# A change to a kernel

A Trainium2 kernel in raw Bass. Each change is traced through the code before it is run; then its result is given, and at the end why.

## The inputs

From the reference program:

~~~python
D_MODEL = 1024
BATCH = 1
SEQ = 512
DEPTH = 2
N_EVEN = (DEPTH + 1) // 2
N_ODD = DEPTH // 2
POOL_WINDOWS = (2, 4, 8, 16)
POOL_GROUPS = 4
POOL_WIDTH = D_MODEL // 2
POOL_GDIM = POOL_WIDTH // POOL_GROUPS
SGU_GROUPS = 4
SGU_WIDTH = D_MODEL // 2
SGU_GDIM = SGU_WIDTH // SGU_GROUPS
SGU_CHUNK = 128
EVEN_IN = POOL_WIDTH + 2 * SGU_WIDTH
EVEN_MIX = POOL_WIDTH + SGU_WIDTH
NSA_HEADS = 8
NSA_KV_GROUPS = 2
NSA_HPG = NSA_HEADS // NSA_KV_GROUPS
NSA_HEAD_DIM = 64
NSA_WIDTH = NSA_HEADS * NSA_HEAD_DIM
NSA_KV_WIDTH = NSA_KV_GROUPS * NSA_HEAD_DIM
CMP_BLOCK = 32
CMP_STRIDE = 16
CMP_HIDDEN = 128
SEL_BLOCK = 64
SEL_TOPK = 16
WINDOW = 512
Q_BLOCK = 128
FORCE_SCORE = 1.0e4
ROPE_THETA = 500000.0
ROPE_DIM = NSA_HEAD_DIM // 4
RET_HEADS = 4
RET_HEAD_DIM = 128
RET_WIDTH = RET_HEADS * RET_HEAD_DIM
RET_CHUNK = 128
RET_THETA = 10000.0
ODD_IN = NSA_WIDTH + 6 * NSA_KV_WIDTH + 3 * NSA_HEADS + 4 * RET_WIDTH
ODD_MIX = NSA_WIDTH + RET_WIDTH
NEG_INF = -1.0e30
SEG = 128
def setup_inputs(seed=0):
    out = dict(first_inputs(seed))
    for name, value in second_inputs(seed + 1).items():
        if name != "x":
            out[name + "_2"] = value
    return out
def setup_inputs(seed=0):
    import zlib
    import numpy as np
    out = dict(_drawn_inputs(seed))
    spreads = {}
    factors = {'ev_sgu_ln_b': 4.5,
     'od_cmp_k_pos': 8.0,
     'attn_norm_2': 3.878,
     'out_norm_dil_2': 5.611,
     'out_norm_fox_2': 5.974,
     'ffn_norm_2': 7.216,
     'b_router_group_2': 8.0,
     'b_router_expert_2': 8.0,
     'final_norm_2': 2.728}
    for name, (base, spread) in spreads.items():
        noise = np.random.default_rng([zlib.crc32(name.encode()), seed]).standard_normal(out[name].shape)
        drawn = base * np.exp(spread * noise) if base else spread * noise
        out[name] = __import__('jax').numpy.asarray(drawn.astype(out[name].dtype))
    for name, factor in factors.items():
        out[name] = (out[name] * factor).astype(out[name].dtype)
    return out
~~~

## The kernel

This version passes the check below. Parts that the changes do not touch are left out, as marked.

~~~python
import numpy as np
from contextlib import ExitStack
import concourse.bass as bass
from concourse import mybir
fp32 = mybir.dt.float32
fp32r = mybir.dt.float32r
bf16 = mybir.dt.bfloat16
i32 = mybir.dt.int32
ALU = mybir.AluOpType
ACT = mybir.ActivationFunctionType
AX = mybir.AxisListType
P = 128
D = 1024
T = 512
MT = T // P
KT = D // P
# ... lines 17 to 21 left out
DH = 64
NH = 8
# ... lines 24 to 35 left out
QC, KC_, VC_, KS_, VS_, KW_, VW_, GT_ = 0, 512, 640, 768, 896, 1024, 1152, 1280
RQ_, RK_, RV_, RG_ = 1304, 1816, 2328, 2840
QA_, KA_, VA_, QF_, KF_, VF_, FP_ = 0, 512, 1024, 1536, 2048, 2560, 3072
TW = 640
class Chain:
    def __init__(self, eng, sem, base=0):
        self.eng, self.sem, self.n = eng, sem, base
# ... lines 43 to 47 left out
def program(nc, a, out):
    h2_dram = nc.dram_tensor("h2_rows", [T, D], fp32).ap()
    slot_dram = nc.dram_tensor("expert_rows", [NB * HB, D], fp32).ap()
    bias_dram = nc.dram_tensor("distance_bias", [NH, TW], fp32).ap()
    ctx = ExitStack()
    with ctx:
        def sb(name, shape, dt=fp32):
            return ctx.enter_context(nc.sbuf_tensor(name, shape, dt))
        def sem(name):
            return ctx.enter_context(nc.semaphore(name))
# ... lines 58 to 61 left out
        OPS_R = nc.alloc_sbuf_tensor_at("OPS_R", [P, 2 * KT, T], fp32r, offset=OPS_AT)
# ... lines 63 to 65 left out
        HTH, HTL = OPS_R[:, 0:KT], OPS_R[:, KT:2 * KT]
        BIAS = OPS[:, KT:KT + NH]
        X = sb("X", [P, MT, D])
        Y = sb("Y", [P, MT, D])
        Z = sb("Z", [P, MT * OD])
        ST_AT = -(-nc.sbuf_base // 32) * 32
        sb("st_area", [P, 2112])
        ST = nc.alloc_sbuf_tensor_at("ST", [P, 2112], fp32, offset=ST_AT)
        ST_R = nc.alloc_sbuf_tensor_at("ST_R", [P, 2112], fp32r, offset=ST_AT)
        WK = sb("WK", [P, 3072])
# ... lines 76 to 78 left out
        SIL = WK[:, 0:1536].rearrange("p (s n) -> p s n", s=3)
        RAW = WK[:, 2048:3072].rearrange("p (s n) -> p s n", s=2)
        GP = sb("GP", [P, 2, D])
        STG = sb("STG", [P, 1056])
        ident = sb("ident", [P, P])
        ones = sb("ones", [P, P])
# ... lines 85 to 89 left out
        gains = sb("gains", [P, 7, KT])
        stat = sb("stat", [P, 64])
        PB = ctx.enter_context(nc.psum_tensor("PB", [P, 8, 512], fp32))
# ... lines 93 to 99 left out
        chunks = []
# ... lines 101 to 112 left out
        def split_chunk(eng, name, n, it=0):
# ... lines 114 to 121 left out
        def split_to(eng, name, n):
            for c in range(split_done[name], min(n, len(chunks))):
                if chunks[c]["words"]:
                    split_chunk(eng, name, c)
            split_done[name] = max(n, split_done[name])
        def wait_split(eng, n, it=0):
            eng.wait_ge(s_wlo, it * 3 + chunks[n]["splits"])
        def parts(n):
            o, w = (n % 3) * WR, chunks[n]["words"]
            return RING_R[:, o + HW:o + HW + w], RING_R[:, o:o + w]
        def product(o, x, w, start, stop):
            nc.tensor.matmul(o, x[0], w[0], start=start, stop=False)
            nc.tensor.matmul(o, x[0], w[1], start=False, stop=False)
            return nc.tensor.matmul(o, x[1], w[0], start=False, stop=stop)
# ... lines 136 to 142 left out
        class Sig:
            def __init__(self, name, total):
                if name not in shared:
                    shared[name] = [sem(name), 0]
                self.sem, self.base = shared[name]
                shared[name][1] += total
            def at(self, v):
                return self.sem, v + self.base
# ... lines 151 to 164 left out
            def squares(self, act, m):
                if self.src_by_tile:
                    act.wait_ge(self.ready[0][m], 16)
                else:
                    act.wait_ge(self.ready[0], self.ready[1](m))
                for i, (c0, c1) in enumerate(self.parts):
                    nc.scalar.activation(SIL[:, 0:2, :].rearrange("p a b -> p (a b)")[:, 0:c1 - c0],
                                         self.src[:, m, c0:c1], ACT.Square,
                                         accum_out=stat[:, 8 * i + m:8 * i + m + 1]).then_inc(self.sq.sem, 1)
                    act.wait_ge(*self.sq.at(m * len(self.parts) + i + 1))
                    nc.scalar.activation(stat[:, 16 + 8 * i + m:17 + 8 * i + m], stat[:, 8 * i + m:8 * i + m + 1],
                                         ACT.Sqrt, bias=stat[:, 60:61], scale=1.0 / (c1 - c0)).then_inc(self.stats.sem, 1)
# ... lines 177 to 189 left out
            def rows_scaled(self, dve, m):
                dve.wait_ge(*self.rec.at(m + 1))
                turned = lambda x: x.rearrange("q (p k) -> q p k", k=KT)
                nc.vector.scalar_tensor_tensor(Y[:, m, :].rearrange("q (k p) -> q p k", k=KT), turned(self.src[:, m, :]),
                                               stat[:, 32 + m:33 + m], turned(self.rows), ALU.mult, ALU.mult
                                               ).then_inc(self.xn.sem, 1)
            def reciprocals(self, dve, m):
                np_ = len(self.parts)
                for i in range(np_):
                    dve.wait_ge(*self.stats.at(m * np_ + i + 1))
                    nc.vector.reciprocal(stat[:, 32 + 8 * i + m:33 + 8 * i + m],
                                         stat[:, 16 + 8 * i + m:17 + 8 * i + m]).then_inc(self.rec.sem, 1)
# ... lines 202 to 339 left out
        class Down:
# ... lines 341 to 363 left out
                def chunk_ready(j):
                    wait_split(pe, self.n0 + j)
                    if self.ffn:
                        pe.wait_ge(*self.xlo.at(j + 1))
                    else:
                        for k in (2 * j, 2 * j + 1):
                            self.ready_k(pe, self.order[k])
                def tile(j, kk, m):
                    wh, wl = [x.rearrange("p (k n) -> p k n", n=D) for x in parts(self.n0 + j)]
                    n, k = 2 * j + kk, self.order[2 * j + kk]
                    for hf in range(2):
                        c, w = slice(m * P, (m + 1) * P), slice(hf * 512, (hf + 1) * 512)
                        t = product(PB[:, 2 * m + hf, :], (HTH[:, k % KT, c], HTL[:, k % KT, c]),
                                    (wh[:, kk, w], wl[:, kk, w]), start=(n == 0), stop=(n == self.nk - 1))
                    return t
# ... lines 379 to 430 left out
            def squares(self, act, m):
                act.wait_ge(*self.mm.at(m + 1))
                nc.scalar.activation(SIL[:, 0:2, :], PB[:, 2 * m:2 * m + 2, :], ACT.Square,
                                     accum_out=stat[:, m:m + 1]).then_inc(self.sq.sem, 1)
                act.wait_ge(*self.sq.at(m + 1))
                nc.scalar.activation(stat[:, 48 + m:49 + m], stat[:, m:m + 1], ACT.Sqrt,
                                     bias=stat[:, 60:61], scale=1.0 / D).then_inc(self.st.sem, 1)
            def added(self, dve, m):
# ... lines 439 to 488 left out
            def rows_act(self, act, norm):
                self.splits(act, "act")
                for m in range(MT):
                    norm.squares(act, m)
            def rows_dve(self, dve, norm):
# ... lines 494 to 515 left out
            def ready(self):
                return self.xr.sem, lambda m: self.xr.base + m + 1
# ... lines 518 to 558 left out
                def tile(it, k):
                    n, last = self.n0 + k, isinstance(it, int) and it * 3 + k == FT - 1
                    wait_split(pe, n, it)
                    pe.wait_ge(*self.hid.at(it * 3 + (k + 1)))
                    w = [x.rearrange("p (t k n) -> p t k n", t=2, k=KT) for x in parts(n)]
                    for t in range(2):
                        for kk in range(KT):
                            x = products(k, t, kk, w, slice(0, T))
                            if last and (t, kk) == (1, 1):
                                x.then_inc(self.rows01.sem, 1)
                        x.then_inc((self.gm if t == 0 else self.um).sem, 1)
# ... lines 570 to 573 left out
                def tile(it, k):
                    act.wait_ge(*self.gm.at(it * 3 + (k + 1)))
                    act.wait_ge(*self.hid.at(it * 3 + (k + 1)))
                    nc.scalar.activation(SIL[:, k, :], PB[:, BANK[k], :], ACT.Silu).then_inc(self.sl.sem, 1)
                    split_chunk(act, "act", self.n0 + k + 2, it)
# ... lines 579 to 584 left out
                def tile(it, k):
                    split_chunk(dve, "dve", self.n0 + k + 2, it)
                    if isinstance(it, int) and it * 3 + k == FT - 1:
                        down.split_hidden(dve, "dve", 0)
                    dve.wait_ge(*self.sl.at(it * 3 + (k + 1)))
                    dve.wait_ge(*self.um.at(it * 3 + (k + 1)))
                    nc.vector.tensor_tensor(Zt[:, bass.ds(it * 3 + k, 1), :].rearrange("p a t -> p (a t)"),
                                            PB[:, BANK[k] + 1, :], SIL[:, k, :], ALU.mult).then_inc(self.hid.sem, 1)
# ... lines 593 to 597 left out
        def wait_gain(eng, r):
            eng.wait_ge(s_gain[r % 2], 16 * (r // 2 + 1))
        def load_gain(eng, r):
            src = gain_rows[r].rearrange("(a n) -> a n", a=1).to_broadcast([P, D])
# ... lines 602 to 685 left out
        def even_act(act):
            act.wait_ge(e_bn, 2 * MT)
            nc.scalar.activation(stat[:, 40:44], bnag[:, :, 1], ACT.Sqrt, bias=stat[:, 61:62], scale=1.0).then_inc(e_sd.sem, 1)
            for g in range(4):
# ... lines 690 to 693 left out
                if g >= 1:
                    act.wait_ge(*e_pm.at(g))
                    nc.scalar.activation(mixed[:, g - 1, :], PB[:, 3 + (g - 1) % 2, :], ACT.Copy,
                                         scale=pscale[:, g - 1:g]).then_inc(e_ya.sem, 1)
# ... lines 698 to 809 left out
        def angles_dve(dve, ch):
            dve.wait_ge(s_od, 16 * 11)
            ang, kk, t1 = [SIL[:, i, 0:MT * 72] for i in range(3)]
# ... lines 813 to 1011 left out
        def cmp_turn(pe, i):
# ... lines 1013 to 1018 left out
            for g in range(2):
                for m in range(MT):
                    rows = Zo[:, m, base + g * DH:base + (g + 1) * DH]
# ... lines 1022 to 1025 left out
        def cmp_blocks(i):
            dve = nc.vector
            dve.wait_ge(s_od, 16 * 11)
            for g in range(2):
                dve.wait_ge(c_t, 2 * i + g + 1)
                src = PB[:, g, 1:T]
# ... lines 1032 to 1071 left out
            def at(*calls):
                def go(pe):
                    for f, x in calls:
                        f(pe, x)
                return go
# ... lines 1077 to 1151 left out
        NSA = [(c, i, r) for c in range(4) for i in range(MT) for r in range(2)]
        NU = len(NSA)
# ... lines 1154 to 1158 left out
        Pc = WK[:, 1024:2048].rearrange("p (a n) -> p a n", a=2)
        PTc = WK[:, 2048:3072].rearrange("p (a n) -> p a n", a=2)
# ... lines 1161 to 1167 left out
        a_s = Sig("attn_scores", NU)
        a_mx = Sig("attn_max", NU)
        a_ex = Sig("attn_exp", 2 * NU)
        a_t = Sig("attn_PT_mm", 2 * NU)
        a_pa = Sig("attn_PT_head0", NU)
# ... lines 1173 to 1180 stand in the diff
            def scores(u):
                c, i, r = NSA[u]
                w = width(u)
                if u >= 2:
                    pe.wait_ge(*a_ex.at(2 * u - 2))
                for a in range(2):
                    h = slice(a * DH, (a + 1) * DH)
# ... lines 1188 to 1192 left out
            def turned(u):
                for a in range(2):
                    pe.wait_ge(*normed_at(u, a))
                    for b in range(width(u) // P):
                        t = nc.tensor.transpose(PB[:, 4 + a, b * P:(b + 1) * P], PRn[u % 2][:, a, b * P:(b + 1) * P], ident[:])
                    t.then_inc(a_t.sem, 1)
# ... lines 1199 to 1205 left out
            def values(u):
# ... lines 1207 to 1213 left out
                nb = width(u) // P
                for b in range(nb):
                    for a in range(2):
                        v0 = (VS_, VW_)[r] + a * DH
# ... lines 1218 to 1270 left out
        def nsa_act(act):
            def exps(u):
# ... lines 1273 to 1275 left out
                for a in range(2):
                    nc.scalar.activation(PRn[u % 2][:, a, 0:width(u)], PB[:, 2 * (u % 2) + a, 0:width(u)], ACT.Exp,
                                         bias=nmax[:, u % 2, a:a + 1],
                                         accum_out=nden[:, u // 2 % 4, u % 2, a:a + 1]).then_inc(a_ex.sem, 1)
            exps(0)
            for u in range(NU):
                if u + 1 < NU:
                    exps(u + 1)
                if u == 1:
                    act.wait_ge(a_cr, 2)
                    nc.scalar.activation(WK[:, 1024:2048], WK[:, 1024:2048], ACT.Exp).then_inc(a_ce, 1)
                if u in CMP_AT:
                    act.wait_ge(a_cs, CMP_AT[u] + 2)
                    nc.scalar.activation(PTc[:, CMP_AT[u], :], PB[:, 7, :], ACT.Copy).then_inc(a_cp, 1)
# ... lines 1290 to 1295 left out
                if u in SPLIT_AT:
                    split_to(act, "act", d_od.n0 + SPLIT_AT[u])
                act.wait_ge(*a_t.at(2 * u + 1))
                w = width(u)
                nc.scalar.activation(PTn[u % 2][:, 0, 0:w], PB[:, 4, 0:w], ACT.Copy).then_inc(a_pa.sem, 1)
            act.wait_ge(*a_o.at(4))
            y_high(act, 3, 7)
        def nsa_dve(dve):
            def maxima(u):
                dve.wait_ge(*a_s.at(u + 1))
                b = 2 * (u % 2)
                nc.vector.tensor_reduce(nmax[:, u % 2, :], PB[:, b:b + 2, 0:width(u)], AX.X, ALU.max, negate=True).then_inc(a_mx.sem, 1)
            def normed(u):
                dve.wait_ge(*a_ex.at(2 * u + 2))
# ... lines 1310 to 1316 stand in the diff
            cs = PB[:, 4:6, :].rearrange("p a (j n) -> p a j n", n=NQ)
            nc.vector.tensor_reduce(cmax[:], cs, AX.X, ALU.max, negate=True).then_inc(a_cr, 1)
            dve.wait_ge(a_cr, 1)
            dve.wait_ge(*t_gn.at(RH))
            nc.vector.tensor_tensor(Pc.rearrange("p a (j n) -> p a j n", n=NQ), cs,
                                    cmax[:].unsqueeze(3).to_broadcast([P, 2, 16, NQ]), ALU.add).then_inc(a_cr, 1)
            for u in range(NU):
                normed(u)
                if u + 2 < NU:
                    maxima(u + 2)
                if u == 2:
                    dve.wait_ge(a_ce, 1)
                    nc.vector.tensor_reduce(cden[:], Pc.rearrange("p a (j n) -> p a j n", n=NQ), AX.X, ALU.add).then_inc(a_cr, 1)
                    dve.wait_ge(a_cr, 3)
                    nc.vector.reciprocal(cden[:], cden[:]).then_inc(a_cr, 1)
# ... lines 1332 to 1338 left out
                if u - 1 in SPLIT_AT:
                    split_to(dve, "dve", d_od.n0 + SPLIT_AT[u - 1])
                dve.wait_ge(*a_t.at(2 * u + 2))
                w = width(u)
                nc.vector.tensor_copy(PTn[u % 2][:, 1, 0:w], PB[:, 5, 0:w]).then_inc(a_pb.sem, 1)
            y_low(dve, 3, 7)
# ... lines 1345 to 1352 stand in the diff
            g = 12 * a + 3 * c + 1 + r
            return eng.tensor_scalar(p, p, nosc[:, u % 4, a:a + 1], gate_s[:, i, g:g + 1], ALU.mult, ALU.mult)
        def nsa_pool(pool):
# ... lines 1356 to 1363 stand in the diff
                    p = Pc[:, a, :].rearrange("p (j n) -> p j n", n=NQ)
                    nc.gpsimd.tensor_tensor(p, p, cden[:, a, :].unsqueeze(2).to_broadcast([P, 16, NQ]), ALU.mult).then_inc(a_cr, 1)
# ... lines 1366 to 1369 left out
        d_od = Down("od_out", KT, a["od_w_out"][0], 2, y_ready, order=Y_SEQ, ready_m=lambda eng, m: eng.wait_ge(*y_lo.at(KT)))
        n4 = Norm("n4", X, d_od.ready(), [(0, D)], gain=3)
        f1 = GateUp("ffn1", n4, a["ffn_w_gate"][1], a["ffn_w_up"][1])
        d_f1 = Down("ffn1_down", FT, a["ffn_w_down"][1], 3, ffn=f1)
        n5 = Norm("n5", X, d_f1.ready(), [(0, D)], gain=4)
        Z2 = Z[:, 0:MT * W2].rearrange("p (m n) -> p m n", m=MT)
        Z2 = Z[:, 0:MT * W2].rearrange("p (m n) -> p m n", m=MT)
        turned_in = lambda base: [Z2[:, m, base:base + 512] for m in range(MT)]
        qk_T = [WK[:, 0:2048].rearrange("p (c t) -> p c t", c=4), turned_in(KA_), turned_in(QA_), turned_in(KF_)]
        kdT, qdT, kfT, qfT = [[t[:, c, :] for c in range(4)] if i == 0 else t for i, t in enumerate(qk_T)]
        T_SETS = [(KA_, kdT, 1.0), (QA_, qdT, 0.125), (KF_, kfT, 1.0), (QF_, qfT, 0.125)]
        PR2 = ST[:, 0:2048].rearrange("p (s a n) -> p s a n", s=2, a=2)
        PT2 = turned_in(QF_)
        PT2 = [[PT2[2 * s + a].rearrange("p (k n) -> p k n", k=4) for a in range(2)] for s in range(2)]
        JUNK = WK[:, 2048:3072]
        rb = sb("rb", [NH * 4, NH])
        bfr = sb("bfr", [NH, 1])
# ... lines 1387 to 1390 left out
        g_dr = sem("forget_dram")
        g_ck = sem("forget_table")
# ... lines 1393 to 1396 left out
        q_mm2 = sem("two_T_mm")
        q_te = {"act": sem("two_T_act"), "dve": sem("two_T_dve")}
# ... lines 1399 to 1405 stand in the diff
        p_2 = Proj("in2", n5, a["w_in_2"][0], FP_, Z2, alt, order=[1, 0, 2, 4, 3, 5], banks=4)
        def forget_split_act():
            nc.scalar.wait_ge(s_2, 16 * 3)
            nc.scalar.wait_ge(b_dr, 16)
            nc.scalar.activation(fp_h, fp_raw, ACT.Copy).then_inc(g_w, 1)
# ... lines 1411 to 1413 left out
        def forget_pe(pe):
            pe.wait_ge(g_w, 2)
            turned_wait(pe, 2)
            wh, wl = [x.rearrange("p (k n) -> p k n", k=KT) for x in (fp_h, fp_l)]
# ... lines 1418 to 1423 left out
        def turn_pe(s):
            def go(pe):
                base = T_SETS[s][0]
                p_2.wait_cols(pe, (1, 2, 4, 5)[s])
# ... lines 1428 to 1436 left out
        def turn_take(s):
            def go(eng):
                base, dst, scale = T_SETS[s]
# ... lines 1440 to 1479 left out
        def bias_dve(dve):
            dve.wait_ge(b_mm, 1)
            for k, (c0, c1) in enumerate(((0, 512), (512, TW))):
                nc.vector.tensor_tensor(brow[:, c0:c1], PB[0:NH, 4 + k, 0:c1 - c0], badd[:, c0:c1], ALU.add).then_inc(b_sb, 1)
        bias_raw = [GP[:].rearrange("p s n -> p (s n)").rearrange("p (h t) -> p h t", h=4), Y[:, :, 512:1024]]
        def load_bias(pool, half):
            src = bass.AP(bias_dram.tensor, half * 4 * TW, [[1, P], [TW, 4], [1, T]])
            pool.dma_start(bias_raw[half], src).then_inc(b_ld, 16)
        TWO = [(f, c, i) for f in range(2) for c in range(4) for i in range(MT)]
        NU2 = len(TWO)
        Y2_AT = {24: 0, 26: 1, 27: 2, 29: 3}
        tmin = sb("two_min", [P, 2, 2])
        tden = sb("two_den", [P, 4, 2])
        t_qk = Sig("attn_scores", NU2)
        t_mx = Sig("attn_max", 2 * NU2)
        t_ex = Sig("attn_exp", 2 * NU2)
# ... lines 1496 to 1522 stand in the diff
                                         start=True, stop=(f == 0))
                if f == 1:
                    for a in range(2):
# ... lines 1526 to 1597 stand in the diff
                                         bias=tmin[:, u % 2, a:a + 1], scale=-1.0,
                                         accum_out=tden[:, u % 4, a:a + 1]).then_inc(t_ex.sem, 1)
            exps(0)
# ... lines 1601 to 1682 stand in the diff
        brt = Zr(36)
        strict = Zr(P)
# ... lines 1685 to 1885 left out
        def load_down(eng, s):
            for b in range(2):
                rows = slice((2 * pair_of[s] + b) * P, (2 * pair_of[s] + b + 1) * P)
                eng.dma_start(moe_d[s % 2][:, b].rearrange("p j n -> p (j n)"), w_rows[2][rows, :]
                              ).then_inc(m_wd[s % 2], 16)
        def moe_sync(sp):
            def load_gate_up(p):
                for b in range(2):
                    rows = slice((2 * p + b) * P, (2 * p + b + 1) * P)
# ... lines 1895 to 2071 left out
        def last_dve(dve):
# ... lines 2073 to 2080 left out
            def normed(m):
                dve.wait_ge(*l_st.at(m + 1))
                nc.vector.reciprocal(stat[:, 32 + m:33 + m], stat[:, 16 + m:17 + m]).then_inc(l_r.sem, 1)
                dve.wait_ge(*l_r.at(m + 1))
                nc.vector.scalar_tensor_tensor(Y[:, m, :], X[:, m, :], stat[:, 32 + m:33 + m], GP[:, 1, :],
                                               ALU.mult, ALU.mult).then_inc(l_y.sem, 1)
# ... lines 2087 to 2091 left out
        def last_act(act):
            nc.scalar.activation(stat[:, 62:63], stat[:, 60:61], ACT.Sqrt)
            for m in range(MT):
                act.wait_ge(*l_a.at(2 * (m + 1)))
                nc.scalar.activation(SIL[:, 0:2, :].rearrange("p a b -> p (a b)"), X[:, m, :], ACT.Square,
                                     accum_out=stat[:, m:m + 1]).then_inc(l_sq.sem, 1)
                act.wait_ge(*l_sq.at(m + 1))
                nc.scalar.activation(stat[:, 16 + m:17 + m], stat[:, m:m + 1], ACT.Sqrt, bias=stat[:, 60:61],
                                     scale=1.0 / D).then_inc(l_st.sem, 1)
# ... lines 2101 to 2104 left out
        def _(sp):
            sp.wait_ge(s_init, 1)
            sp.dma_start(ident[:], a["c_ident"]).then_inc(s_const, 16)
            x_v = a["x"][0].rearrange("(m p) n -> p m n", p=P)
            sp.dma_start(X[:, 0, :], x_v[:, 0, :]).then_inc(s_x[0], 16)
            load_chunk(sp, 0)
            sp.dma_start(X[:, 1, :], x_v[:, 1, :]).then_inc(s_x[1], 16)
            sp.dma_start(X[:, 2, :], x_v[:, 2, :]).then_inc(s_x[2], 16)
            sp.dma_start(X[:, 3, :], x_v[:, 3, :]).then_inc(s_x[3], 16)
            load_chunk(sp, 1)
            load_chunk(sp, 2)
# ... lines 2116 to 2121 stand in the diff
                sp.wait_ge(*l_y.at(m + 1))
                sp.dma_start(out_v[:, m, :], Y[:, m, :]).then_inc(s_out, 16)
            sp.wait_ge(s_out, 16 * MT)
        @block.gpsimd
        def _(pool):
            nc.gpsimd.memset(ones[:], 1.0).then_inc(s_init, 1)
            nc.gpsimd.memset(hidc[:], 0.0).then_inc(c_z, 1)
            nc.gpsimd.memset(zero_b[:], 0.0).then_inc(c_z, 1)
            nc.gpsimd.memset(stat[:, 60:61], 1e-6).then_inc(s_init, 1)
            nc.gpsimd.memset(stat[:, 61:62], 1e-5).then_inc(s_init, 1)
            for i, v in enumerate((a["ln_mix_pre"][0], a["ln_mix_pre"][1], a["ln_ffn_pre"][0], a["ln_ffn_pre"][1],
                                   a["attn_norm_2"][0])):
                pool.dma_start(gains[:, i, :], v.rearrange("(k p) -> p k", p=P), allow_slow_non_contiguous=True
# ... lines 2135 to 2159 left out
            for dst, src in ((bfr[:], a["b_forget_2"].rearrange("a h -> h a")), (rb[:], a["rel_bias_2"]),
                             (ST[:, 2048:2048 + KT * NH].rearrange("p (k n) -> p k n", k=KT),
                              a["w_in_2"][0].rearrange("(k p) n -> p k n", p=P)[:, :, FP_:FP_ + NH])):
                pool.dma_start(dst, src, allow_slow_non_contiguous=True).then_inc(s_2, 16)
            for dst, src in ((ohot, a["c_onehot"]), (badd, a["c_badd"].to_broadcast([NH, TW]))):
                pool.dma_start(dst, src, allow_slow_non_contiguous=True).then_inc(s_2b, 16)
# ... lines 2166 to 2170 left out
            pool.wait_ge(*d_f0.xr.at(MT))
# ... lines 2172 to 2182 left out
            pool.wait_ge(*d_f1.xr.at(MT))
            load_bias(pool, 0)
            pool.wait_ge(*n5.ready_tile(MT - 1))
            load_bias(pool, 1)
# ... lines 2187 to 2200 stand in the diff
                             (brt[:, 4:36], a["b_router_expert_2"].to_broadcast([P, NE])),
                             (strict, a["c_strict"]),
                             (Z[:, o_io:o_io + n_io], a["c_iotas"])):
                pool.dma_start(dst, src, allow_slow_non_contiguous=True).then_inc(s_rc, 16)
            moe_clear(pool)
            for m in range(MT):
                pool.wait_ge(*n6.xn.at(m + 1))
                pool.dma_start(h2_dram[m * P:(m + 1) * P, :], Y[:, m, :]).then_inc(s_h2, 16)
# ... lines 2209 to 2211 left out
        def _(act):
            act.wait_ge(s_init, 3)
            nc.scalar.activation(stat[:, 62:63], stat[:, 60:61], ACT.Sqrt).then_inc(s_init, 1)
# ... lines 2215 to 2223 left out
            n1.squares(act, 3)
            n1.scale(act, 3)
# ... lines 2226 to 2234 left out
            d_od.act(act, n4)
            f1.act(act)
# ... lines 2237 to 2243 stand in the diff
        @block.vector
        def _(dve):
            dve.wait_ge(s_const, 16)
            n1.reciprocals(dve, 0)
            dve.wait_ge(s_gain_n1, 16)
            n1.reciprocals(dve, 1)
            n1.evac(dve, 0)
            split_to(dve, "dve", 1)
            n1.low(dve, 0)
            n1.evac(dve, 1)
            n1.reciprocals(dve, 2)
            n1.low(dve, 1)
            n1.reciprocals(dve, 3)
            n1.evac(dve, 2)
            n1.low(dve, 2)
            n1.evac(dve, 3)
# ... lines 2260 to 2268 left out
            d_od.dve(dve, n4)
            f1.dve(dve, d_f1)
# ... lines 2271 to 2277 stand in the diff
        @block.tensor
        def _(pe):
            pe.wait_ge(s_init, 3)
            pe.wait_ge(s_const, 16)
            n1.turn(pe, 0)
            n1.turn(pe, 1)
            p_ev.pe(pe, {(0, 0, 1): lambda pe: n1.turn(pe, 2), (0, 0, 2): lambda pe: n1.turn(pe, 3)})
# ... lines 2285 to 2291 left out
            d_od.pe(pe, n4)
            f1.pe(pe, d_od)
# ... lines 2294 to 2300 stand in the diff
    f = np.float32
    p, c = np.arange(P)[:, None], np.arange(P)[None, :]
# ... lines 2303 to 2349 left out
~~~

## The check

Each version is built for the chip and then run in the instruction-level simulator with its race detector on. The run must end, and the outputs must be finite and agree with the reference within bounds. A version can fail by a data race, a semaphore race, a deadlock, NaN or inf, wrong values, a read of memory that it has not written, or a refusal by the build. The simulator fills memory that was never written with NaN and refuses most reads of bytes that still belong to an earlier tile.

## Change 1, to the kernel above

~~~diff
--- before.py
+++ after.py
@@ -1173,8 +1173,8 @@
         a_pb = Sig("attn_PT_head1", NU)
         a_o = Sig("attn_out_mm", 4)
         a_r = Sig("attn_scale", NU)
-        a_n0 = sem("attn_rows_head0")
-        a_n1 = sem("attn_rows_head1")
+        a_n0 = Sig("attn_rows_head0", NU // 2)
+        a_n1 = Sig("attn_rows_head1", NU + NU // 2)
         def width(u):
             return (NSA[u][1] + 1) * P
         def nsa_pe(pe):
@@ -1310,7 +1310,7 @@
                 nc.vector.reciprocal(nosc[:, u % 4, 0:2], nden[:, u // 2 % 4, u % 2, :]).then_inc(a_r.sem, 1)
                 dve.wait_ge(*a_r.at(u + 1))
                 if width(u) > 2 * P:
-                    rows_scaled(nc.vector, u, 0).then_inc(a_n0, 1)
+                    rows_scaled(nc.vector, u, 0).then_inc(a_n0.sem, 1)
             maxima(0)
             maxima(1)
             dve.wait_ge(a_cs, 1)
@@ -1345,8 +1345,8 @@
         def normed_at(u, a):
             wide = sum(width(v) > 2 * P for v in range(u + 1))
             if a == 0 and width(u) > 2 * P:
-                return a_n0, wide
-            return a_n1, 2 * (u + 1) - wide - (1 if a == 0 else 0)
+                return a_n0.at(wide)
+            return a_n1.at(2 * (u + 1) - wide - (1 if a == 0 else 0))
         def rows_scaled(eng, u, a):
             c, i, r = NSA[u]
             p = PRn[u % 2][:, a, 0:width(u)]
@@ -1356,8 +1356,8 @@
             for u in range(NU):
                 pool.wait_ge(*a_r.at(u + 1))
                 if width(u) <= 2 * P:
-                    rows_scaled(nc.gpsimd, u, 0).then_inc(a_n1, 1)
-                rows_scaled(nc.gpsimd, u, 1).then_inc(a_n1, 1)
+                    rows_scaled(nc.gpsimd, u, 0).then_inc(a_n1.sem, 1)
+                rows_scaled(nc.gpsimd, u, 1).then_inc(a_n1.sem, 1)
                 if u in (2, 4):
                     a = u // 2 - 1
                     pool.wait_ge(a_cr, 5)
@@ -1399,7 +1399,7 @@
         lfT, ltT = STG[0:NH, 0:512], STG[0:NH, 512:1024]
         leT, lzT = JUNK[0:NH, 0:512], JUNK[0:NH, 512:1024]
         c_dram = nc.dram_tensor("forget_sums", [NH, T], fp32).ap()
-        CK = HTL.bitcast(fp32)
+        CK = [Y[:, h % 4, h // 4 * 512:h // 4 * 512 + 512] for h in range(NH)]
         g_w = sem("forget_weights_split")
         fp_raw = ST[:, 2048:2048 + KT * NH]
         fp_h, fp_l = ST_R[:, 0:KT * NH], ST_R[:, 2048:2048 + KT * NH]
@@ -1496,27 +1496,51 @@
         t_tr = Sig("attn_PT_mm", 2 * NU2)
         t_pa = Sig("attn_PT_head0", NU2)
         t_pb = Sig("attn_PT_head1", NU2)
-        t_pv = Sig("attn_out_mm", NU2)
+        t_out = Sig("attn_out_mm", 8)
         t_iv = Sig("attn_scale", NU2)
-        t_oe = Sig("attn_out", NU2)
+        t_n0 = Sig("attn_rows_head0", NU2 // 2)
+        t_n1 = Sig("attn_rows_head1", NU2 + NU2 // 2)
         t_sq = Sig("norm_square", 2 * MT)
         t_st = Sig("norm_stats", 2)
         t_rs = Sig("norm_rstd", 2)
-        t_yn = {"dil": sem("two_dil_normed"), "act": sem("two_fox_normed_act"), "dve": sem("two_fox_normed_dve")}
-        t_ym = Sig("attn_yT_mm", KT)
+        t_acc = sem("two_squares_added")
+        t_ss = sem("two_squares_mm")
+        t_sc = sem("two_squares_taken")
+        t_half = sem("two_dil_out_mm")
+        t_hx = sem("two_dil_out_added")
         t_yh = Sig("attn_y_high", KT)
         t_yl = Sig("attn_y_low", KT)
+        ACC = [JUNK[:, 0:512], WK[:, 0:512]]
+        SQ = JUNK[:, 512:1024]
+        SUMS_AT = 22
         def width2(u):
             return (TWO[u][2] + 1) * P
-        def turn_y2(k, bank):
+        def normed2_at(u, a):
+            wide = sum(width2(v) > 2 * P for v in range(u + 1))
+            if a == 0 and width2(u) > 2 * P:
+                return t_n0.at(wide)
+            return t_n1.at(2 * (u + 1) - wide - (1 if a == 0 else 0))
+        def rows2_scaled(eng, u, a):
+            p = PR2[:, u % 2, a, 0:width2(u)]
+            return eng.tensor_scalar(p, p, tden[:, u % 4, a:a + 1], None, ALU.mult)
+        def sums_pe(pe, f, o):
+            pe.wait_ge(t_acc, 3 * (f + 1))
             for m in range(MT):
-                t = nc.tensor.transpose(PB[:, bank, m * P:(m + 1) * P], Y[:, m, k * P:(k + 1) * P], ident[:])
-            t.then_inc(t_ym.sem, 1)
+                t = nc.tensor.matmul(o[:, m:m + 1], ACC[f][:, m * P:(m + 1) * P], ones[:, 0:1], start=True, stop=True)
+            t.then_inc(t_ss, 1)
+        def sums_dve(dve, f, o):
+            dve.wait_ge(t_ss, f + 1)
+            nc.vector.tensor_copy(stat[:, 8 + 4 * f:12 + 4 * f], o).then_inc(t_sc, 1)
+        DIL_SUMS, FOX_SUMS = PB[:, 0, 508:512], PB[:, 6, 0:4]
         def two_pe(pe):
             def scores(u):
                 f, c, i = TWO[u]
                 w = width2(u)
                 q, k = ((qdT, kdT), (qfT, kfT))[f]
+                if u >= 2:
+                    pe.wait_ge(*t_ex.at(2 * u - 2))
+                if u == SUMS_AT + 2:
+                    sums_pe(pe, 0, DIL_SUMS)
                 for a in range(2):
                     h = slice(a * DH, (a + 1) * DH)
                     t = nc.tensor.matmul(PB[:, 2 * (u % 2) + a, 0:w], q[c][h, i * P:(i + 1) * P], k[c][h, 0:w],
@@ -1526,72 +1550,64 @@
                         t = nc.tensor.matmul(PB[:, 2 * (u % 2) + a, i * P:w], ident_b[:], causal_b[:], start=False, stop=True)
                 t.then_inc(t_qk.sem, 1)
             def turned(u):
-                pe.wait_ge(*t_ex.at(2 * u + 2))
-                if u:
-                    pe.wait_ge(*t_pa.at(u))
-                    pe.wait_ge(*t_pb.at(u))
                 for a in range(2):
+                    pe.wait_ge(*normed2_at(u, a))
                     for b in range(width2(u) // P):
                         t = nc.tensor.transpose(PB[:, 4 + a, b * P:(b + 1) * P], PR2[:, u % 2, a, b * P:(b + 1) * P], ident[:])
                     t.then_inc(t_tr.sem, 1)
             def values(u):
                 f, c, i = TWO[u]
-                if u:
-                    pe.wait_ge(*t_oe.at(u))
+                n = 4 * f + c
+                if i == 0 and n >= 2:
+                    pe.wait_ge(*t_yl.at(n - 1))
+                    pe.wait_ge(*t_sq.at(n - 1))
                 pe.wait_ge(*t_pa.at(u + 1))
                 pe.wait_ge(*t_pb.at(u + 1))
                 v0 = (VA_, VF_)[f] + c * P
                 nb = width2(u) // P
-                for a in range(2):
-                    for b in range(nb):
-                        t = nc.tensor.matmul(PB[:, 6, a * DH:(a + 1) * DH], PT2[u % 2][a][:, b, :],
-                                             Z2[:, b, v0 + a * DH:v0 + (a + 1) * DH], start=(b == 0), stop=(b == nb - 1))
-                t.then_inc(t_pv.sem, 1)
+                for b in range(nb):
+                    for a in range(2):
+                        t = nc.tensor.matmul(PB[a * DH:(a + 1) * DH, 6 + n % 2, i * P:(i + 1) * P],
+                                             Z2[:, b, v0 + a * DH:v0 + (a + 1) * DH], PT2[u % 2][a][:, b, :],
+                                             start=(b == 0), stop=(b == nb - 1))
+                if i == MT - 1:
+                    t.then_inc(t_out.sem, 1)
             p_2.wait_all(pe)
             turned_wait(pe, 4)
             scores(0)
             scores(1)
             for u in range(NU2):
-                turned(u)
                 if u + 2 < NU2:
                     scores(u + 2)
                 if u >= 1:
                     values(u - 1)
-                if u in Y2_AT:
-                    k = Y2_AT[u]
-                    pe.wait_ge(t_yn["dil"], MT)
-                    if k:
-                        pe.wait_ge(*t_yl.at(k))
-                    turn_y2(k, 7)
+                turned(u)
             values(NU2 - 1)
-        def two_last_pe(pe):
-            pe.wait_ge(t_yn["act"], 2)
-            pe.wait_ge(t_yn["dve"], 2)
-            for k in range(4, KT):
-                turn_y2(k, k)
-        def y2_high(act, k, bank):
-            act.wait_ge(*t_ym.at(k + 1))
-            nc.scalar.activation(HTH[:, k, :], PB[:, bank, :], ACT.Copy, scale=gains[:, 5, k:k + 1]).then_inc(t_yh.sem, 1)
-        def y2_low(dve, k, bank):
+        def y2_high(act, k):
+            act.wait_ge(*t_out.at(k + 1))
+            nc.scalar.activation(HTH[:, k, :], PB[:, 6 + k % 2, :], ACT.Copy, scale=gains[:, 5, k:k + 1]).then_inc(t_yh.sem, 1)
+        def y2_low(dve, k):
             dve.wait_ge(*t_yh.at(k + 1))
-            nc.vector.scalar_tensor_tensor(HTL[:, k, :], PB[:, bank, :], gains[:, 5, k:k + 1], HTH[:, k, :].bitcast(fp32),
+            dve.wait_ge(*t_sq.at(k + 1))
+            nc.vector.scalar_tensor_tensor(HTL[:, k, :], PB[:, 6 + k % 2, :], gains[:, 5, k:k + 1], HTH[:, k, :].bitcast(fp32),
                                            ALU.mult, ALU.subtract).then_inc(t_yl.sem, 1)
-        def square2(act, half, m):
-            n = MT * half + m
-            if n >= 2:
-                act.wait_ge(*t_sq.at(n - 1))
-            nc.scalar.activation(JUNK[:, n % 2 * 512:n % 2 * 512 + 512], Y[:, m, half * 512:(half + 1) * 512], ACT.Square,
-                                 accum_out=stat[:, 4 * half + m:4 * half + m + 1]).then_inc(t_sq.sem, 1)
+        def square2(act, k):
+            f, c = k // 4, k % 4
+            if k:
+                act.wait_ge(t_acc, 3 * f + max(c - 1, 0))
+            nc.scalar.activation(SQ if c else ACC[f], PB[:, 6 + k % 2, :], ACT.Square).then_inc(t_sq.sem, 1)
         def root2(act, half):
-            act.wait_ge(*t_sq.at(MT * (half + 1)))
-            nc.scalar.activation(stat[:, 16 + 4 * half:20 + 4 * half], stat[:, 4 * half:4 * half + 4], ACT.Sqrt,
+            act.wait_ge(t_sc, half + 1)
+            nc.scalar.activation(stat[:, 24 + 4 * half:28 + 4 * half], stat[:, 8 + 4 * half:12 + 4 * half], ACT.Sqrt,
                                  bias=stat[:, 60:61], scale=1.0 / 512).then_inc(t_st.sem, 1)
         def rstd2(dve, half):
             dve.wait_ge(*t_st.at(half + 1))
-            nc.vector.reciprocal(stat[:, 32 + 4 * half:36 + 4 * half], stat[:, 16 + 4 * half:20 + 4 * half]).then_inc(t_rs.sem, 1)
+            nc.vector.reciprocal(stat[:, 40 + 4 * half:44 + 4 * half], stat[:, 24 + 4 * half:28 + 4 * half]).then_inc(t_rs.sem, 1)
         def two_act(act):
             def exps(u):
                 act.wait_ge(*t_mx.at(2 * u + 2))
+                if u >= 2:
+                    act.wait_ge(*t_tr.at(2 * u - 2))
                 w = width2(u)
                 for a in range(2):
                     nc.scalar.activation(PR2[:, u % 2, a, 0:w], PB[:, 2 * (u % 2) + a, 0:w], ACT.Exp,
@@ -1601,82 +1617,158 @@
             for u in range(NU2):
                 if u + 1 < NU2:
                     exps(u + 1)
+                if u >= 5 and u % 4 == 1:
+                    y2_high(act, u // 4 - 1)
+                    square2(act, u // 4 - 1)
+                if u == SUMS_AT + 1:
+                    split_to(act, "act", d_2.n0 + 3)
                 act.wait_ge(*t_tr.at(2 * u + 1))
                 w = width2(u)
                 nc.scalar.activation(PT2[u % 2][0][:, 0:w // P, :].rearrange("p k n -> p (k n)"), PB[:, 4, 0:w], ACT.Copy
                                      ).then_inc(t_pa.sem, 1)
-                if 17 <= u < 21:
-                    act.wait_ge(*t_oe.at(NU2 // 2))
-                    square2(act, 0, u - 17)
-                if u == 21:
-                    root2(act, 0)
-                if u - 1 in Y2_AT:
-                    y2_high(act, Y2_AT[u - 1], 7)
-            for m in range(MT):
-                act.wait_ge(*t_oe.at(NU2 - MT + m + 1))
-                square2(act, 1, m)
+            y2_high(act, KT - 1)
+            square2(act, KT - 1)
+            root2(act, 0)
             root2(act, 1)
-            act.wait_ge(*t_rs.at(2))
-            for m in range(2):
-                nc.scalar.activation(Y[:, m, 512:1024], Y[:, m, 512:1024], ACT.Copy, scale=stat[:, 36 + m:37 + m]
-                                     ).then_inc(t_yn["act"], 1)
-            for k in range(4, KT):
-                y2_high(act, k, k)
         def two_dve(dve):
             def maxima(u):
                 f, c, i = TWO[u]
                 w = width2(u)
                 dve.wait_ge(*t_qk.at(u + 1))
+                if u == SUMS_AT + 2:
+                    sums_dve(dve, 0, DIL_SUMS)
                 for a in range(2):
                     h = 2 * c + a
-                    table = CK[:, h, 0:w] if f else bias_raw[h // 4][:, h % 4, w - 1::-1]
+                    table = CK[h][:, 0:w] if f else bias_raw[h // 4][:, h % 4, w - 1::-1]
                     s = PB[:, 2 * (u % 2) + a, 0:w]
                     nc.vector.tensor_tensor_reduce(s, s, table, -1.0, 3.0e38, ALU.add, ALU.min, tmin[:, u % 2, a:a + 1]
                                                    ).then_inc(t_mx.sem, 1)
-            def inverse(u):
+            def normed(u):
+                dve.wait_ge(*t_ex.at(2 * u + 2))
                 nc.vector.reciprocal(tden[:, u % 4, :], tden[:, u % 4, :]).then_inc(t_iv.sem, 1)
-            def scaled(u):
-                f, c, i = TWO[u]
-                dve.wait_ge(*t_iv.at(u + 1))
-                dve.wait_ge(*t_pv.at(u + 1))
-                y = Y[:, i, f * 512 + c * P:f * 512 + (c + 1) * P]
-                nc.vector.tensor_tensor(y.rearrange("p (a d) -> p a d", a=2), PB[:, 6, 0:P].rearrange("p (a d) -> p a d", a=2),
-                                        tden[:, u % 4, :].unsqueeze(2).to_broadcast([P, 2, DH]), ALU.mult).then_inc(t_oe.sem, 1)
+                if width2(u) > 2 * P:
+                    dve.wait_ge(*t_iv.at(u + 1))
+                    rows2_scaled(nc.vector, u, 0).then_inc(t_n0.sem, 1)
             dve.wait_ge(b_ld, 32)
             maxima(0)
             maxima(1)
             for u in range(NU2):
+                normed(u)
+                if u + 2 in (16, 24):
+                    dve.wait_ge(g_ck, 16 * (u // 8))
+                if u + 2 < NU2:
+                    maxima(u + 2)
+                if u >= 6 and u % 4 == 2:
+                    y2_low(dve, u // 4 - 1)
+                if u == SUMS_AT + 2:
+                    split_to(dve, "dve", d_2.n0 + 3)
                 dve.wait_ge(*t_tr.at(2 * u + 2))
                 w = width2(u)
                 nc.vector.tensor_copy(PT2[u % 2][1][:, 0:w // P, :].rearrange("p k n -> p (k n)"), PB[:, 5, 0:w]).then_inc(t_pb.sem, 1)
-                if u + 2 == NU2 // 2:
-                    dve.wait_ge(g_ck, 16)
-                if u + 2 < NU2:
-                    maxima(u + 2)
-                dve.wait_ge(*t_ex.at(2 * u + 2))
-                inverse(u)
-                if u:
-                    scaled(u - 1)
-                if u == 22:
-                    rstd2(dve, 0)
-                if u - 1 in Y2_AT:
-                    y2_low(dve, Y2_AT[u - 1], 7)
-            scaled(NU2 - 1)
+            y2_low(dve, KT - 1)
+            rstd2(dve, 0)
+            sums_dve(dve, 1, FOX_SUMS)
             rstd2(dve, 1)
-            dve.wait_ge(*t_rs.at(2))
-            for m in range(2, MT):
-                nc.vector.tensor_scalar(Y[:, m, 512:1024], Y[:, m, 512:1024], stat[:, 36 + m:37 + m], None, ALU.mult
-                                        ).then_inc(t_yn["dve"], 1)
-            for k in range(4, KT):
-                y2_low(dve, k, k)
         def two_pool(pool):
-            pool.wait_ge(*t_rs.at(1))
+            def added(k):
+                f, c = k // 4, k % 4
+                if c:
+                    pool.wait_ge(*t_sq.at(k + 1))
+                    if c >= 2:
+                        pool.wait_ge(t_acc, 3 * f + c - 1)
+                    nc.gpsimd.tensor_tensor(ACC[f], ACC[f], SQ, ALU.add).then_inc(t_acc, 1)
+            for u in range(NU2):
+                pool.wait_ge(*t_iv.at(u + 1))
+                if width2(u) <= 2 * P:
+                    rows2_scaled(nc.gpsimd, u, 0).then_inc(t_n1.sem, 1)
+                rows2_scaled(nc.gpsimd, u, 1).then_inc(t_n1.sem, 1)
+                if u >= 6 and u % 4 == 2:
+                    added(u // 4 - 1)
+            added(KT - 1)
+        def load_sums(sp, half):
+            if half == 0:
+                sp.wait_ge(g_dr, 16)
+            else:
+                sp.wait_ge(*t_mx.at(NU2))
+            src = bass.AP(c_dram.tensor, half * 4 * T, [[0, P], [T, 4], [1, T]])
+            sp.dma_start(Y[:, :, half * 512:(half + 1) * 512], src).then_inc(g_ck, 16)
+        d_2 = Down("out2", KT, a["w_out_2"][0], None, lambda eng, k: eng.wait_ge(*t_yl.at(k + 1)))
+        n6 = Norm("n6", X, d_2.ready(), [(0, D)], rows=GP[:, 0, :], split=False)
+        def out2_pe(pe):
+            def tile(j, m, start, stop):
+                wh, wl = [x.rearrange("p (k n) -> p k n", n=D) for x in parts(d_2.n0 + j)]
+                for kk in range(2):
+                    k, c = 2 * j + kk, slice(m * P, (m + 1) * P)
+                    for hf in range(2):
+                        w = slice(hf * 512, (hf + 1) * 512)
+                        t = product(PB[:, 2 * m + hf, :], (HTH[:, k, c], HTL[:, k, c]), (wh[:, kk, w], wl[:, kk, w]),
+                                    start=(start and kk == 0), stop=(stop and kk == 1))
+                return t
+            def chunk_ready(j):
+                wait_split(pe, d_2.n0 + j)
+                pe.wait_ge(*t_yl.at(2 * j + 2))
+            for j in range(2):
+                chunk_ready(j)
+                for m in range(MT):
+                    if (j, m) == (0, 2):
+                        pe.wait_ge(*t_yl.at(KT))
+                        sums_pe(pe, 1, FOX_SUMS)
+                    if (j, m) == (0, 3):
+                        pe.wait_ge(t_sc, 2)
+                    t = tile(j, m, j == 0, j == 1)
+                    if j == 1:
+                        t.then_inc(t_half, 1)
+                if j == 0:
+                    t.then_inc(d_2.free.sem, 1)
             for m in range(MT):
-                nc.gpsimd.tensor_scalar(Y[:, m, 0:512], Y[:, m, 0:512], stat[:, 32 + m:33 + m], None, ALU.mult
-                                        ).then_inc(t_yn["dil"], 1)
-        d_2 = Down("out2", KT, a["w_out_2"][0], None, lambda eng, k: eng.wait_ge(*t_yl.at(k + 1)),
-                   ready_m=lambda eng, m: eng.wait_ge(*t_yl.at(2 * m + 2)))
-        n6 = Norm("n6", X, d_2.ready(), [(0, D)], rows=GP[:, 0, :], split=False)
+                pe.wait_ge(t_hx, m + 1)
+                for j in (2, 3):
+                    if m == 0:
+                        chunk_ready(j)
+                    if m == MT - 1:
+                        n6.turn(pe, j - 2)
+                    t = tile(j, m, j == 2, j == 3)
+                t.then_inc(d_2.mm.sem, 1)
+        def out2_act(act):
+            split_to(act, "act", d_2.n0 + 4)
+            for m in range(MT):
+                n6.squares(act, m)
+        def out2_dve(dve):
+            def half(f, m):
+                src = PB[:, 2 * m:2 * m + 2, :].rearrange("p a b -> p (a b)")
+                return nc.vector.scalar_tensor_tensor(X[:, m, :], src, stat[:, 40 + 4 * f + m:41 + 4 * f + m], X[:, m, :],
+                                                      ALU.mult, ALU.add)
+            def dil_added(m):
+                dve.wait_ge(t_half, m + 1)
+                dve.wait_ge(*t_rs.at(1))
+                half(0, m).then_inc(t_hx, 1)
+            def added(m):
+                dve.wait_ge(*d_2.mm.at(m + 1))
+                dve.wait_ge(*t_rs.at(2))
+                dve.wait_ge(t_hx, m + 1)
+                half(1, m).then_inc(d_2.xr.sem, 1)
+            dil_added(0)
+            dil_added(1)
+            dil_added(2)
+            split_to(dve, "dve", d_2.n0 + 4)
+            dil_added(3)
+            wait_gain(dve, 4)
+            added(0)
+            n6.reciprocals(dve, 0)
+            n6.rows_scaled(dve, 0)
+            added(1)
+            n6.reciprocals(dve, 1)
+            n6.rows_scaled(dve, 1)
+            added(2)
+            n6.evac(dve, 0)
+            n6.reciprocals(dve, 2)
+            n6.rows_scaled(dve, 2)
+            n6.evac(dve, 1)
+            added(3)
+            n6.evac(dve, 2)
+            n6.reciprocals(dve, 3)
+            n6.rows_scaled(dve, 3)
+            n6.evac(dve, 3)
         o_ = [0]
         Zr = lambda words: (Z[:, o_[0]:o_[0] + words], o_.__setitem__(0, o_[0] + words))[0]
         wrt = Zr(KT * 36).rearrange("p (k n) -> p k n", k=KT)
@@ -2116,6 +2208,9 @@
             for n in range(3, len(chunks)):
                 if n == d_od.n0 + 3:
                     moe_fill(sp)
+                if n == d_2.n0 + 3:
+                    load_sums(sp, 0)
+                    load_sums(sp, 1)
                 load_chunk(sp, n)
             moe_sync(sp)
             for m in range(MT):
@@ -2187,14 +2282,10 @@
             nc.gpsimd.memset(lzT, 0.0).then_inc(g_z, 1)
             pool.wait_ge(g_ch, 5)
             pool.dma_start(c_dram[:, :], ltT).then_inc(g_dr, 16)
-            pool.wait_ge(g_dr, 16)
-            pool.wait_ge(*p_2.mm.at((MT + 1) * len(p_2.cols)))
-            pool.dma_start(CK.rearrange("p h t -> p (h t)"), bass.AP(c_dram.tensor, 0, [[0, P], [1, NH * T]])).then_inc(g_ck, 16)
-            pool.wait_ge(*t_mx.at(NU2))
+            two_pool(pool)
             load_gain(pool, 4)
             load_gain(pool, 5)
-            two_pool(pool)
-            pool.wait_ge(*t_pv.at(NU2))
+            pool.wait_ge(*t_out.at(KT))
             for dst, src in ((wrt[:, :, 0:4], a["w_router_group_2"][0].rearrange("(p k) n -> p k n", p=P)),
                              (wrt[:, :, 4:36], a["w_router_expert_2"][0].rearrange("(p k) n -> p k n", p=P)),
                              (brt[:, 0:4], a["b_router_group_2"].to_broadcast([P, 4])),
@@ -2237,7 +2328,7 @@
             d_f1.act(act, n5)
             p_2.take(act, "act", {0: forget_split_act, 3: forget_act}, {1: turn_take(0), 2: turn_take(1), 4: turn_take(2), 5: turn_take(3)})
             two_act(act)
-            d_2.rows_act(act, n6)
+            out2_act(act)
             router_act(act)
             moe_act(act)
             last_act(act)
@@ -2271,7 +2362,7 @@
             d_f1.dve(dve, n5)
             p_2.take(dve, "dve", {0: forget_split_dve, 3: forget_dve}, {1: turn_take(0), 2: turn_take(1), 4: turn_take(2), 5: turn_take(3)})
             two_dve(dve)
-            d_2.rows_dve(dve, n6)
+            out2_dve(dve)
             router_dve(dve)
             moe_dve(dve)
             last_dve(dve)
@@ -2294,7 +2385,7 @@
             d_f1.pe(pe, n5)
             p_2.pe(pe, {**d_f1.turns(n5), (1, 1): turn_pe(0), (2, 1): turn_pe(1), (3, 1): forget_pe, (4, 1): turn_pe(2), (5, 1): turn_pe(3)})
             two_pe(pe)
-            d_2.pe(pe, n6, two_last_pe)
+            out2_pe(pe)
             router_pe(pe)
             moe_pe(pe)
 def shape_constants():
~~~

### Trace

1. Hunks in order.
- `a_n0`, `a_n1` become `Sig`s of 16 and 48 counts, with `.sem` and `.at` edits at their users.
- `CK` moves from `HTL` to eight 512-word blocks of `Y`.
- The two-branch block: new `t_out`, `t_n0`, `t_n1`, `t_acc`, `t_ss`, `t_sc`, `t_half`, `t_hx`. Rows of `PR2` are scaled before the transpose. Values go transposed into banks 6/7. Squares accumulate in `ACC` (`JUNK[:, 0:512]`, `WK[:, 0:512]`) and `SQ`. Row sums use bank 0 columns 508:512 and bank 6 columns 0:4.
- `load_sums` adds two DMAs on SP into the halves of `Y`, both on `g_ck`. `out2_pe/act/dve` replace `Down`'s routines.
- SP calls `load_sums` before chunk `d_2.n0 + 3`. Pool runs `two_pool` before the gains and waits on `t_out`. The last three hunks swap calls.

2. Do the shared counters stay aligned? NU = 4*4*2 = 32, and i = 2, 3 are wide, so 16 units give `a_n0` 16 increments. Pool gives 2*16 + 16 = 48 to `a_n1`. These equal NU//2 and NU + NU//2. NU2 is also 32, so `t_n0` and `t_n1` agree. `t_out` fires at i == 3 only, 8 times; `t_sq` has 8. Closed.

3. Score loop, u = 0, 1, 2. `exps(2)` writes `PR2[:, 0]` after `t_tr.at(2)`, both transposes of unit 0. `scores(2)` writes banks 0/1 after `t_ex.at(2)`. `maxima(2)` writes `tmin[:, 0]` after `normed(0)` waited `t_ex.at(2)`. `turned(u)` follows `values(u - 1)`, which waited `t_pa.at(u)` and `t_pb.at(u)`, so banks 4/5 are drained. `PT2[u % 2]` is rewritten only after `t_tr` of unit u, behind `values(u - 2)` on PE. Matmuls complete in program order by the Trainium skill's TensorE page. `tden[:, u % 4]` is reused at u + 4, after `turned(u + 2)`. Closed.

4. `normed2_at`: at u = 2 (wide), a = 0 needs `t_n0` 1, and a = 1 needs `t_n1` 2*3 - 1 = 5. Pool has given 2 + 2 + 1 = 5. At u = 31, a = 1 needs 64 - 16 = 48. Closed.

5. Banks 6/7. Head halves write partitions 0-63 and 64-127, different quadrants, so the interleaved `start=(b == 0)` groups do not clear each other's bits. A new i clears bits in the bank but not finished data, as the PSUM page states. Bank 6 is reused at n = 2 after `t_yl.at(1)` and `t_sq.at(1)`; `y2_low` waits `t_sq.at(k + 1)`, so ACT and DVE do not meet there. Closed.

6. Squares. k = 1 writes `SQ` with wait 0; k = 2 waits `t_acc` 1, k = 3 waits 2, k = 4 and 5 wait 3. Pool adds after `t_sq.at(k + 1)`, at u = 10, 14, 18, then 26, 30 and the end, reaching 6. `ACC[1]` covers `kdT` tile 0, last read by scores of u = 3 and written for k = 4 at u = 21. `sums_pe(0)` needs 3, reached at pool u = 18. Closed.

7. Bank 0 columns 508:512. `sums_pe(0)` runs inside `scores(24)` after `t_ex.at(46)`, before that unit's `start=True`. Even units have widths 128 or 384, so the columns are not overwritten. DVE copies after `t_qk.at(25)`, and PE returns to bank 0 only after `exps(24)`, itself behind `maxima(24)`. Closed.

8. `load_sums`. Half 0 waits `g_dr`, half 1 waits `t_mx.at(NU2)` = 32, which is 2 per unit through u = 15. Is bias data overwritten early? `bias_raw[1]` is read by `maxima` of u = 8..15 only, so no. Addresses: heads 0..3 land in `Y[:, h, 0:512]`, heads 4..7 in `Y[:, h - 4, 512:1024]`, matching `CK`. `Y[:, :, 0:512]` is written behind `g_dr`, itself issued after Pool's `n5.ready_tile(MT - 1)` wait; the body of that wait is left out.

9. Counting on `g_ck`. DVE has `if u + 2 in (16, 24): dve.wait_ge(g_ck, 16 * (u // 8))`. At u = 14 it waits 16, before `maxima(16)`; at u = 22 it waits 32. Both DMAs end in `.then_inc(g_ck, 16)`. What stops the second DMA from adding to `g_ck` before the wait for 16 is met? SP issues it after `t_mx` 32, reached by `maxima(15)`, called at u = 13. That precedes DVE's wait on `g_ck` at u = 14 and does not depend on it. SP itself never waits for `g_ck` 16 between the DMAs.
So the first DMA can be unfinished when the second is issued, and increments of either can bring the semaphore to 16. The Trainium skill's DMA page warns of this: two DMAs in flight sharing a semaphore let the later one's early engine completions fill the count, and completion is not FIFO per issuing engine. Being on one SP queue does not order them.
The wait for 32 is sound, since it is the total. The wait for 16 is not. The surrounding code keeps separate semaphores where a partial wait is needed: `s_x[0]`, `s_x[1]`, `s_gain[r % 2]`. `b_ld` is waited for at its total, 32.

10. Does a hidden order exist? `g_dr` orders the source write, not the two `load_sums` DMAs. `t_mx` comes from DVE instructions that read `bias_raw`, not `CK`. The only `g_ck` waits are those two on DVE. None closes it. If the count is met by the wrong DMA, `maxima(16)` also reads `CK[0]` without order against the first DMA, but the ambiguous wait is met earlier.

11. Deadlock in the output product. SP loads `d_2.n0..+2` before `load_sums`, so splits at u = 23/24 have data. Chunk `n0 + 3` needs the free signal at the end of j = 0. There PE waits `t_sc` 2, given by `sums_dve(1)`, which needs `t_ss` 2 from m = 2 and follows `rstd2(0)`, fed by `root2(0)`. No cycle. `dil_added(m)` follows `t_half`, and PE restarts banks 2m, 2m + 1 after `t_hx`. `n6.turn(pe, 0)` and `(pe, 1)` are issued at m = 3, when `xn` 1 and 2 come before `evac(0)` and `evac(1)`. Turns 2 and 3 are not in `out2_pe`; `router_pe` is left out.

12. Arithmetic: `HTH` and `HTL` carry the gain, and `stat[:, 40 + 4 * f + m]` scales each token row, with sums over 512 features. Chunks 0, 1 are k = 0..3 and chunks 2, 3 are k = 4..7. Closed. FOX_SUMS in bank 6 is written after `t_yl.at(KT)` and read before tile m = 3 through `t_sc`.

13. Weighing. The ring, PSUM and norm handoffs close on printed waits. The open fault is `g_ck`: its wait for 16 at u = 14 can be met by increments from either `load_sums` DMA, independent of which schedule happens to be fast. The forecast is a report of a semaphore race there, with the unordered `CK` read behind it.

Verdict before the run: it fails with a semaphore race (chance of passing: 22 in 100).

### Result

The version failed with a semaphore race.

~~~text
SemaphoreRace: DVE (I-3847) waits for semaphore $197 forget_table >= 16, which can be met by SP (I-413) (incremented it to 16) and also by SP (I-415) (incremented it to 32): on hardware the wait may pass after either.
~~~

## Trying a fix

Step 9 found this fault. `forget_table` is `g_ck`: I-3847 is DVE's wait for 16, and SP's I-413 and I-415 are the two `load_sums` DMAs. The second must be issued only after the first has completed; a wait on SP supplies that without another semaphore.

~~~diff
--- before.py
+++ after.py
@@ -1691,4 +1691,5 @@
             else:
                 sp.wait_ge(*t_mx.at(NU2))
+                sp.wait_ge(g_ck, 16)
             src = bass.AP(c_dram.tensor, half * 4 * T, [[0, P], [T, 4], [1, T]])
             sp.dma_start(Y[:, :, half * 512:(half + 1) * 512], src).then_inc(g_ck, 16)
~~~

With the wait, every increment of the second DMA follows the full 16 of the first, so DVE's wait for 16 proves the first half of `CK` landed. Its wait for 32 stays the total. The first DMA needs only `g_dr`, so SP's new wait closes no cycle. The count stays 32 and no semaphore is added. The remaining risk is a second fault that the first hid, likely in the `n6` turns or other handoffs resting on left-out lines. Chance of passing: 82 in 100.

The patched version deadlocked.

~~~text
DeadlockException: Deadlock detected!
simulate(): machine quiescent with 55 timeline(s) still parked — deadlock:
  core 0 I-10815: parked on DeviceAcquire { device: Engine { engine: PE, component: WAIT_STAGE }, role: OTHER, parts: DeviceParts { mask: 65535, mode: 0 } }
  core 0 I-10815: parked on SemWait { wait: SyncWait { sync_type: semaphore, id: 223, ant_name: Some("expert_gate_up_w0"), wait_mode: sem_ge_imm, wait_value: Some(64), wait_reg: None }, receive_overhead_ns: 29 }
  core 0 I-10816: parked on DeviceAcquire { device: Engine { engine: PE, component: WAIT_STAGE }, role: OTHER, parts: DeviceParts { mask: 65535, mode: 0 } }
  core 0 I-10817: parked on DeviceAcquire { device: Engine { engine: PE, component: WAIT_STAGE }, role: OTHER, parts: DeviceParts { mask: 65535, mode: 0 } }
[cut]
~~~

### A second try, on top of the first

The first fault is gone: no race on `forget_table` is reported, and a deadlock that it hid shows. PE's I-10815 waits for `expert_gate_up_w0` >= 64, the name of a gate-and-up weight load, likely SP's first in `moe_sync`. The message is cut before any SP line. PE is past `out2_pe`, so all four `d_2` chunks were loaded. `out2_pe` gives `d_2.free` one increment, under `if j == 0`; chunk 1 ends in `t_half` only, and chunks 2 and 3 in `mm`. The replaced `Down` routine likely also released chunk 1, perhaps chunk 2, and SP likely waits for that before reusing the ring. A repair can supply those releases behind the last reads. Tile (2, 0) follows chunk 1, and tile (2, 3) ends chunk 2; neither last matmul carries another increment.

~~~diff
--- before.py
+++ after.py
@@ -1730,4 +1730,6 @@
                         n6.turn(pe, j - 2)
                     t = tile(j, m, j == 2, j == 3)
+                    if j == 2 and m in (0, MT - 1):
+                        t.then_inc(d_2.free.sem, 1)
                 t.then_inc(d_2.mm.sem, 1)
         def out2_act(act):
~~~

`d_2.free` now reaches 2 after every matmul of chunk 1 and 3 after every matmul of chunk 2, so a ring wait for either count is met without releasing data too soon. The increments come from PE in order, and SP has loaded chunk 3 before them. The wait that holds SP is not printed: it may name another semaphore, or a later user may share this one's count and be shifted. That leaves real doubt. Chance of passing: 57 in 100.

The patched version passed the check.

The run confirms that the deadlock is gone, in the simulator; the patched version was not run on a chip. The second patch rested on a guess at left-out lines, and no run tested its two increments separately, so it is not shown that both are needed. The try's sentence that SP has loaded chunk 3 before both increments holds only for the second: tile (2, 0) runs before `chunk_ready(3)`, so nothing printed orders the load of chunk 3 before the first. That increment is still behind every matmul of chunk 1 and behind PE's earlier increment. The patch cures both faults. Chunk 1's release now comes later than it could, behind `t_hx` and tile (2, 0); a wait by its consumer for all of `t_half` is another place. A semaphore for each of the two loads, with DVE waiting for 16 on each, would also remove the race on `g_ck`.

## Why change 1 failed

The rule for the race follows from the message and the Trainium skill's DMA page: where a wait counts only one of two DMAs on a semaphore, the other's increments must be ordered after that wait or after the increments that it counts. Here they were ordered after neither. The original kernel had one `CK` DMA and one wait for 16, so no partial count existed. A chip could be harmed too: early engine completions of the second DMA can fill the count while `maxima(16)` reads unlanded bytes of `CK[0]` or `CK[1]` (not run).

The deadlock has its own rule: a routine that replaces another must give every completion signal that other queues still wait for. Before the change `Down`'s own PE routine served `d_2`, and its left-out lines likely gave the missing release. The passing run bears out that `d_2.free` was short. It does not show which wait held SP or whether it asked for 2 or 3.

The trace in hindsight. The forecast of a semaphore race was right, and step 9 decided it. Step 10 rightly found no hidden order.

Step 11's "No cycle" was too wide. It followed PE, ACT and DVE through the output product, but did not ask what releases the ring slot of chunk `d_2.n0 + 1`, for which `out2_pe` gives no increment of `d_2.free.sem`. With `g_ck` mended alone, the kernel deadlocked after `out2_pe`.

Step 13 says too much when it has the ring and norm handoffs close on printed waits: `load_chunk` and `router_pe` are left out, and step 11 itself notes that turns 2 and 3 are not in `out2_pe`. The patched version passed, so the simulator found no fault in the remaining handoffs; that says nothing of the chip.

To carry over. When one DMA is split into two on the same semaphore and a consumer waits for the first half's count, check that the second is issued only after the first's full count has been seen or after the consumer's wait has passed, or that each has its own semaphore. When a routine is replaced, count every signal that the old one gave to other queues, the buffer releases included, against the new one.
